# A change to a kernel

A Trainium2 kernel in Tile. Each change is traced through the code before it is run; then its result is given, and at the end why.

## The inputs

From the reference program:

~~~python
D_MODEL = 1024
BATCH = 1
SEQ = 256
DEPTH = 1
HEAD_DIM = 64
N_HEADS_DIL = 8
N_HEADS_RET = 8
W_DIL = N_HEADS_DIL * HEAD_DIM
W_RET = N_HEADS_RET * HEAD_DIM
MIX_WIDTH = W_DIL + W_RET
N_IN = 3 * W_DIL + 4 * W_RET
IN_SPLITS = (W_DIL, 2 * W_DIL, 3 * W_DIL, 3 * W_DIL + W_RET, 3 * W_DIL + 2 * W_RET, 3 * W_DIL + 3 * W_RET)
DILATED_PATTERNS = ((128, 1), (512, 4), (2048, 16))
BAND_BLOCK = 128
ROPE_THETA = 500000.0
ROT_DIM = HEAD_DIM // 4
RET_THETA = 10000.0
RET_CHUNK = 128
N_MEM = 256
N_HEADS_MEM = 4
MEM_HEAD_DIM = D_MODEL // N_HEADS_MEM
N_EXPERTS = 32
TOP_K = 4
D_FF_EXPERT = D_MODEL
SWIGLU_LIMIT = 7.0
SWIGLU_ALPHA = 1.702
MOE_BLOCK = 256
LN_EPS = 1e-5
DEEPNORM_ALPHA = (2 * DEPTH) ** 0.25
DEEPNORM_BETA = (8 * DEPTH) ** -0.25
kernel_name = "hybrid_dilated_retention_moe_block"
~~~

The reference program's inputs, by name, type and shape:

~~~text
x: float32 [1, 256, 1024]
mem: float32 [1, 256, 1024]
w_in: float32 [1, 1024, 3584]
ret_norm_g: float32 [1, 8, 64]
w_out: float32 [1, 1024, 1024]
ln1_g: float32 [1, 1024]
ln1_b: float32 [1, 1024]
mem_wq: float32 [1, 1024, 1024]
mem_wk: float32 [1, 1024, 1024]
mem_wv: float32 [1, 1024, 1024]
mem_wo: float32 [1, 1024, 1024]
ln2_g: float32 [1, 1024]
ln2_b: float32 [1, 1024]
router_w: float32 [1, 1024, 32]
router_b: float32 [1, 32]
w_gate: float32 [1, 32, 1024, 1024]
b_gate: float32 [1, 32, 1024]
w_up: float32 [1, 32, 1024, 1024]
b_up: float32 [1, 32, 1024]
w_down: float32 [1, 32, 1024, 1024]
b_down: float32 [1, 32, 1024]
ln3_g: float32 [1, 1024]
ln3_b: float32 [1, 1024]
~~~

## The kernel

This version passes the check below.

~~~python
from contextlib import ExitStack
import numpy as np
import concourse.bass as bass
import concourse.tile as tile
from concourse import mybir
from concourse.masks import make_identity
F32 = mybir.dt.float32
F32R = mybir.dt.float32r
BF16 = mybir.dt.bfloat16
I32 = mybir.dt.int32
U32 = mybir.dt.uint32
AF = mybir.ActivationFunctionType
ALU = mybir.AluOpType
AX = mybir.AxisListType
PSUM = bass.MemoryType.PSUM
P = 128
S = 256
D = 1024
NE = 32
NPAIR = NE // 2
CAP = 64
KC = D // P
N8 = 21
N4 = 7
AHEAD = 3
NLOOP = 4
SHIFT = 10000
WARM0 = 9
EPS = 1e-5
ALPHA = 2.0 ** 0.25
LIMIT = 7.0
SWI = 1.702
QA, KA, VA, QR, KR, VR, GR = range(7)
def host_consts():
    def rope(theta, half):
        inv = (1.0 / (np.float32(theta) ** (np.arange(half, dtype=np.float32) / np.float32(half)))).astype(np.float32)
        ang = np.arange(S, dtype=np.float32)[:, None] * inv[None, :]
        c, s = np.cos(ang).astype(np.float32), np.sin(ang).astype(np.float32)
        return np.concatenate([c, -s, s], axis=1)
    rot = np.concatenate([rope(500000.0, 8), rope(10000.0, 32)], axis=1)
    rot = rot.reshape(2, P, 120).transpose(1, 0, 2).reshape(P, 240)
    q = np.arange(P)[:, None]
    dist = P + q - np.arange(S)[None, :]
    n = (dist <= 128).astype(np.float64) + (dist % 4 == 0) + (dist % 16 == 0)
    n = np.where(dist >= 0, n, 0.0)
    mask = np.where(n > 0, np.log(np.maximum(n, 1.0)), -1e30)
    lg = np.log1p(-(2.0 ** (-5.0 - np.arange(8))))
    diff = np.arange(S)[None, :] - np.arange(P)[:, None]
    decay = np.where(diff[:, None, :] >= 0,
                     np.exp(lg[None, :, None] * np.maximum(diff, 0)[:, None, :]), 0.0) * 0.125
    up = (np.arange(P)[:, None] < np.arange(P)[None, :])
    return {
        "c_att": np.ascontiguousarray(np.concatenate([rot, mask], axis=1), dtype=np.float32),
        "c_decay": np.ascontiguousarray(decay, dtype=np.float32),
        "c_upper": np.ascontiguousarray(up, dtype=np.float32),
    }
def bcast_row(ap, n):
    return bass.AP(tensor=ap.tensor, offset=ap.offset, ap=[[0, P], [1, n]])
def hybrid_block(tc, I, out, dbg=None):
    with ExitStack() as ctx:
        _body(tc, tc.nc, ctx, I, out, dbg or {})
def _body(tc, nc, ctx, I, out, dbg):
    const = ctx.enter_context(tc.tile_pool(name="const", bufs=1))
    p8 = ctx.enter_context(tc.tile_pool(name="p8", bufs=N8))
    p4 = ctx.enter_context(tc.tile_pool(name="p4", bufs=N4))
    sm = ctx.enter_context(tc.tile_pool(name="sm", bufs=2))
    mm = ctx.enter_context(tc.tile_pool(name="mm", bufs=3, space=PSUM))
    tr = ctx.enter_context(tc.tile_pool(name="tr", bufs=2, space=PSUM))
    manual = ExitStack()
    manual.enter_context(tc.manual_schedule())
    live = [0]
    reserve = [0]
    def tile8(shape, dt=F32, weight=False):
        live[0] += 1
        assert live[0] <= N8, live
        if not weight and reserve[0]:
            reserve[0] -= 1
        return p8.tile([P] + shape, dt, name="t8", tag="t8")
    def free8(n=1, keep=0):
        live[0] -= n
        reserve[0] += keep
    def tile4(shape, dt=F32):
        return p4.tile([P] + shape, dt, name="t4", tag="t4")
    def mm_tile():
        return mm.tile([P, 1024], F32, name="mm", tag="mm")
    def tr_tile():
        return tr.tile([P, 512], F32, name="tr", tag="tr")
    def tr4():
        return tr_tile().rearrange("p (c s) -> p c s", c=4)
    def dump(name, ap):
        if name in dbg:
            nc.gpsimd.dma_start(out=dbg[name], in_=ap)
    def split(h, l, src):
        nc.scalar.copy(out=h, in_=src)
        nc.vector.tensor_sub(out=l, in0=src, in1=h.bitcast(F32))
    tok = [slice(0, P), slice(P, S)]
    half = [slice(0, 512), slice(512, 1024)]
    chunks = []
    def block_view(w, c0):
        return w.rearrange("(k p) d -> p k d", p=P)[:, :, c0:c0 + 512]
    def add_block(w, c0, halves=(0, 1)):
        for i in halves:
            chunks.append(block_view(w, c0)[:, 4 * i:4 * i + 4, :])
    w_in = I["w_in"][0]
    blocks = []
    for j in (QA, KA, QR, KR, VA, VR, GR):
        add_block(w_in, 512 * j)
    for i in range(2):
        for c in range(2):
            add_block(I["w_out"][0], 512 * c, (i,))
    add_block(I["mem_wk"][0], 0)
    add_block(I["mem_wk"][0], 512)
    add_block(I["mem_wq"][0], 0)
    add_block(I["mem_wq"][0], 512)
    add_block(I["mem_wv"][0], 0)
    add_block(I["mem_wv"][0], 512)
    for i in range(2):
        for c in range(2):
            add_block(I["mem_wo"][0], 512 * c, (i,))
    NPRE = len(chunks)
    def rows(n, e, kk):
        return I[n][0, e].rearrange("(k p) d -> p k d", p=P)[:, 2 * kk:2 * kk + 2, :]
    for pr in range(NPAIR):
        for n in ("w_gate", "w_up", "w_down"):
            for kk in range(4):
                for e in range(2):
                    chunks.append(rows(n, 2 * pr + e, kk))
    del chunks[-16:]
    def add_cols(n, c0, cn, *parts):
        for ks in parts:
            vs = [I[n][0, NE - 2 + e].rearrange("(k p) d -> p k d", p=P)[:, ks[0]:ks[-1], c0:c0 + cn] for e in range(2)]
            chunks.extend([(vs, [(a - ks[0], b - ks[0]) for a, b in zip(ks, ks[1:])]), None])
    for c in range(2):
        add_cols("w_up", 512 * c, 512, (0, 4), (4, 8))
    add_cols("w_down", 0, 512, (0, 4), (4, 6, 8))
    add_cols("w_down", 512, 256, (0, 4, 8))
    add_cols("w_down", 768, 256, (0, 4, 6, 8))
    wt = []
    def load_next():
        src = chunks[len(wt)]
        if isinstance(src, tuple):
            ts = [tile8(list(v.shape[1:]), weight=True) for v in src[0]]
            wt.extend(ts)
            for k0, k1 in src[1]:
                for t, v in zip(ts, src[0]):
                    nc.sync.dma_start(out=t[:, k0:k1, :], in_=v[:, k0:k1, :])
            return
        t = tile8(list(src.shape[1:]), weight=True)
        wt.append(t)
        nc.sync.dma_start(out=t, in_=src)
    def pump(upto=None):
        while len(wt) < len(chunks) and live[0] + reserve[0] + isinstance(chunks[len(wt)], tuple) < N8 and (upto is None or len(wt) < upto):
            load_next()
    nsplit = [0]
    ready = {}
    def do_split(weight=True):
        n = nsplit[0]
        nsplit[0] += 1
        c, j = divmod(n, 2)
        if c >= NPRE:
            return
        while len(wt) <= c:
            load_next()
        w = tile8([2, 2, 512], F32R, weight=weight)
        split(w[:, 0], w[:, 1], wt[c][:, 2 * j:2 * j + 2, :])
        if j == 1:
            free8()
        ready[n] = (w[:, 0], w[:, 1])
    used = [0]
    kept = [0]
    def step(keep=False):
        n = used[0]
        used[0] += 1
        if not keep:
            free8(kept[0])
            kept[0] = 0
        kept[0] += 1
        while nsplit[0] <= n + AHEAD:
            do_split(not keep)
        pump()
        return ready.pop(n)
    at = {}
    def when(n, *fs):
        at.setdefault(n, []).extend(fs)
    def run_at(n):
        for f in at.pop(n, ()):
            f()
    def mm3(ps, lh, ll, rh, rl, start, stop):
        nc.tensor.matmul(ps, lh, rh, start=start, stop=False)
        nc.tensor.matmul(ps, lh, rl, start=False, stop=False)
        nc.tensor.matmul(ps, ll, rh, start=False, stop=stop)
    def nat_step(ps, a, w, k0, ts=(0, 1)):
        for t in ts:
            for k in range(2):
                kk = k0 + k
                mm3(ps[:, t, :], a[0][:, kk, tok[t]], a[1][:, kk, tok[t]], w[0][:, k, :], w[1][:, k, :],
                    kk == 0, kk == KC - 1)
    def t_step(ps, a, w, k0):
        for k in range(2):
            kk = k0 + k
            for c in range(4):
                cs = slice(c * P, (c + 1) * P)
                mm3(ps[:, c, :], w[0][:, k, cs], w[1][:, k, cs], a[0][:, kk, :], a[1][:, kk, :],
                    kk == 0 and c % 2 == 0, kk == KC - 1 and c % 2 == 1)
    def block(kind, a):
        ps = mm_tile()
        ps = ps.rearrange("p (t d) -> p t d", t=2) if kind is nat_step else ps.rearrange("p (c s) -> p c s", c=4)
        for i in range(4):
            kind(ps, a, step(), 2 * i)
            run_at(used[0] - 1)
        return ps
    x_raw = tile8([KC, S])
    xs = (tile8([KC, S], F32R), tile8([KC, S], F32R))
    decay = tile8([8, S])
    att = tile4([1008])
    js = [slice(2 * j, 2 * j + 2) for j in range(4)]
    w_first = [tile8([4, 512], weight=True) for _ in range(2)]
    wt.extend(w_first)
    def load_x(k):
        nc.sync.dma_start(out=x_raw[:, k, :], in_=I["xT"][:, k, :])
    def load_w(c, k):
        nc.sync.dma_start(out=w_first[c][:, k, :], in_=chunks[c][:, k, :])
    def split_x(k, h=nc.scalar.copy):
        h(out=xs[0][:, k, :], in_=x_raw[:, k, :])
        nc.vector.tensor_sub(out=xs[1][:, k, :], in0=x_raw[:, k, :], in1=xs[0][:, k, :].bitcast(F32))
    for k in (slice(0, 1), slice(1, 2), js[1]):
        load_x(k)
        load_w(0, k)
    for j in range(2):
        load_x(js[2 + j])
        load_w(1, js[j])
    ones = const.tile([P, P], BF16, name="ones")
    nc.vector.memset(ones, 1.0)
    def warm(n):
        pt = tr4()
        for i in range(n):
            nc.tensor.matmul(pt, ones, ones[:, None, :].to_broadcast([P, 4, P]), start=(i == 0), stop=(i == n - 1))
    warm(WARM0)
    load_next()
    nc.sync.dma_start(out=att[:, 0:496], in_=I["c_att"])
    nc.sync.dma_start(out=att[:, 496:1008], in_=bcast_row(I["ret_norm_g"], 512))
    reserve[0] = 7
    pump()
    nc.sync.dma_start(out=decay, in_=I["c_decay"])
    rot = att[:, 0:240].rearrange("p (t d) -> p t d", t=2)
    mask = att[:, 240:496]
    retg = att[:, 496:1008]
    ident = const.tile([P, P], F32, name="ident")
    make_identity(nc, ident)
    half_neg = const.tile([P, 8], F32, name="half_neg")
    nc.gpsimd.memset(half_neg, -0.5)
    w = tile8([2, 2, 512], F32R, weight=True)
    for k in range(2):
        k1 = slice(k, k + 1)
        split_x(k1, nc.vector.tensor_copy)
        split(w[:, 0, k1], w[:, 1, k1], w_first[0][:, k1, :])
    ready[0] = (w[:, 0], w[:, 1])
    nsplit[0] = 1
    split_x(js[1])
    do_split()
    split_x(js[2])
    do_split()
    split_x(js[3])
    free8()
    def rsqrt_eps(o, var, n):
        nc.vector.tensor_scalar_add(out=o, in0=var, scalar1=EPS)
        nc.gpsimd.tensor_tensor(out=o, in0=o, in1=half_neg[:, :n], op=ALU.pow)
    T = {}
    def rotate(ps, dst, t, c0, hf, add):
        n = 2 * hf
        c = rot[:, t, c0:c0 + hf]
        s = rot[:, t, c0 + hf:c0 + 3 * hf]
        ab = tile4([2, 512])
        a = ab[:, 0, 0:8 * n].rearrange("p (h d) -> p h d", h=8)
        b = ab[:, 1, 0:8 * n].rearrange("p (h d) -> p h d", h=8)
        v = ps.rearrange("p (h d) -> p h d", d=64)
        o = dst.rearrange("p (h d) -> p h d", d=64)
        nc.vector.tensor_tensor(out=a.rearrange("p h (a d) -> p h a d", a=2),
                                in0=v[:, :, 0:n].rearrange("p h (a d) -> p h a d", a=2),
                                in1=c[:, None, None, :].to_broadcast([P, 8, 2, hf]), op=ALU.mult)
        nc.vector.tensor_tensor(out=b[:, :, 0:hf], in0=v[:, :, hf:n],
                                in1=s[:, None, 0:hf].to_broadcast([P, 8, hf]), op=ALU.mult)
        nc.vector.tensor_tensor(out=b[:, :, hf:n], in0=v[:, :, 0:hf],
                                in1=s[:, None, hf:n].to_broadcast([P, 8, hf]), op=ALU.mult)
        add.tensor_tensor(out=o[:, :, 0:n], in0=a, in1=b, op=ALU.add)
    def rotated(name, dil):
        ps = T.pop("ps")
        T[name] = tile4([2, 512])
        for t in range(2):
            if dil:
                nc.scalar.copy(out=T[name][:, t, :], in_=ps[:, t, :])
                rotate(ps[:, t, :], T[name][:, t, :], t, 0, 8, nc.vector)
            else:
                rotate(ps[:, t, :], T[name][:, t, :], t, 24, 32, nc.gpsimd)
    def to_t(name, o, i):
        if o not in T:
            T[o] = tile8([2, 4, S])
        for t in range(2):
            pt = tr4()
            for c in range(4):
                nc.tensor.transpose(pt[:, c, :], T[name][:, t, c * P:(c + 1) * P], ident)
            nc.scalar.copy(out=T[o][:, i, :, tok[t]], in_=pt)
    def dil_scores(t, g):
        nk = P * (t + 1)
        qk = T["qk_a"]
        ps = mm_tile()[:, 0:4 * nk].rearrange("p (h k) -> p h k", h=4)
        r = slice(g * 64, g * 64 + 64)
        for i in range(4):
            nc.tensor.matmul(ps[:, i, :], qk[r, 0, i, tok[t]], qk[r, 1, i, 0:nk],
                             start=(i % 2 == 0 if t else i == 0), stop=(i % 2 == 1 if t else i == 3))
        s = tile4([4, nk])
        st = sm.tile([P, 12], F32, name="st", tag="st", bufs=3)
        m = mask[:, S - nk:S]
        nc.vector.scalar_tensor_tensor(out=s, in0=ps, scalar=0.125, in1=m[:, None, :].to_broadcast([P, 4, nk]),
                                       op0=ALU.mult, op1=ALU.add)
        nc.vector.tensor_reduce(out=st[:, 0:4], in_=s, axis=AX.X, op=ALU.max, negate=True)
        T["s", t, g] = s, st
    def dil_exp(t, g):
        s, st = T["s", t, g]
        for i in range(4):
            nc.scalar.activation(out=s[:, i, :], in_=s[:, i, :], func=AF.Exp, bias=st[:, i:i + 1],
                                 accum_out=st[:, 4 + i:5 + i])
    def dil_norm(t, g):
        s, st = T["s", t, g]
        nc.vector.reciprocal(out=st[:, 8:12], in_=st[:, 4:8])
        nc.vector.tensor_tensor(out=s, in0=s, in1=st[:, 8:12].unsqueeze(2).to_broadcast([P, 4, P * (t + 1)]),
                                op=ALU.mult)
    def dil_t(t, g):
        if ("pT", g) not in T:
            T["pT", g] = tile8([4, 384])
        s, st = T["s", t, g]
        for kt in range(t + 1):
            pt = tr4()
            for i in range(4):
                nc.tensor.transpose(pt[:, i, :], s[:, i, kt * P:(kt + 1) * P], ident)
            c0 = (t if kt == 0 else 2) * P
            nc.scalar.copy(out=T["pT", g][:, :, c0:c0 + P], in_=pt)
    def ret_scores(g):
        sT = T["sT", g] = tile8([4, 384])
        qk = T["qk_r"]
        p0 = mm_tile().rearrange("p (h k) -> p h k", h=4)
        p1 = tr4()
        r = slice(g * 64, g * 64 + 64)
        for i in range(4):
            nc.tensor.matmul(p0[:, i, :], qk[r, 1, i, 0:P], qk[r, 0, i, :], start=(i % 2 == 0), stop=(i % 2 == 1))
        for i in range(4):
            nc.tensor.matmul(p1[:, i, :], qk[r, 1, i, P:S], qk[r, 0, i, P:S], start=(i == 0), stop=(i == 3))
        nc.vector.tensor_tensor(out=sT[:, :, 0:S], in0=p0, in1=decay[:, g::2, :], op=ALU.mult)
        nc.vector.tensor_tensor(out=sT[:, :, S:384], in0=p1, in1=decay[:, g::2, 0:P], op=ALU.mult)
    def values(i):
        if i == 0:
            T["v"] = tile8([2, 2, 512])
        nc.scalar.copy(out=T["v"][:, i], in_=T.pop("ps"))
    def dil_out(g):
        v = T["v"]
        po = mm_tile()[:, 0:512].rearrange("p (c s) -> p c s", c=2)
        for i in range(2):
            for e in range(2):
                hd = 4 * g + 2 * i + e
                r = slice(e * 64, e * 64 + 64)
                vs = slice(hd * 64, hd * 64 + 64)
                pT = T["pT", e]
                nc.tensor.matmul(po[r, i, :], v[:, 0, 0, vs], pT[:, hd // 2, 0:S], start=(i == 0), stop=False)
                nc.tensor.matmul(po[r, i, P:S], v[:, 0, 1, vs], pT[:, hd // 2, S:384],
                                 start=False, stop=(i == 1))
        if g == 0:
            T["mix"] = (tile8([KC, S], F32R), tile8([KC, S], F32R))
        mix = T["mix"]
        split(mix[0][:, 2 * g:2 * g + 2, :], mix[1][:, 2 * g:2 * g + 2, :], po)
    def ret_out(t):
        v = T["v"]
        pr = mm_tile()[:, 0:512]
        for hd in range(8):
            hs = slice(hd * 64, hd * 64 + 64)
            sg = T["sT", hd % 2][:, hd // 2]
            nc.tensor.matmul(pr[:, hs], sg[:, tok[t]], v[:, 1, 0, hs], start=(hd == 0), stop=(t == 0 and hd == 7))
            if t:
                nc.tensor.matmul(pr[:, hs], sg[:, S:384], v[:, 1, 1, hs], start=False, stop=(hd == 7))
        pr3 = pr.rearrange("p (h d) -> p h d", d=64)
        if t == 0:
            T["r1"] = tile4([2, 8, 64])
        r1 = T["r1"][:, t]
        st = sm.tile([P, 24], F32, name="rst", tag="rst")
        nc.vector.tensor_reduce(out=st[:, 0:8], in_=pr3, axis=AX.X, op=ALU.add)
        nc.vector.tensor_scalar_mul(out=st[:, 0:8], in0=st[:, 0:8], scalar1=1.0 / 64)
        nc.vector.tensor_tensor(out=r1, in0=pr3, in1=st[:, 0:8].unsqueeze(2).to_broadcast([P, 8, 64]),
                                op=ALU.subtract)
        T["r", t] = r1, st
    def ret_var(t):
        r1, st = T["r", t]
        r2 = tile4([8, 64])
        nc.scalar.activation(out=r2, in_=r1, func=AF.Square)
        nc.vector.tensor_reduce(out=st[:, 8:16], in_=r2, axis=AX.X, op=ALU.add)
        nc.vector.tensor_scalar_mul(out=st[:, 8:16], in0=st[:, 8:16], scalar1=1.0 / 64)
        rsqrt_eps(st[:, 16:24], st[:, 8:16], 8)
    def ret_scale(t):
        r1, st = T["r", t]
        nc.vector.tensor_tensor(out=r1, in0=r1, in1=st[:, 16:24].unsqueeze(2).to_broadcast([P, 8, 64]),
                                op=ALU.mult)
        r1f = r1.rearrange("p h d -> p (h d)")
        nc.gpsimd.tensor_tensor(out=r1f, in0=r1f, in1=retg, op=ALU.mult)
    def gates():
        gps = T.pop("ps")
        gr = T["gr"] = tile4([2, 512])
        nc.scalar.activation(out=gr, in_=gps, func=AF.Sigmoid)
        nc.vector.tensor_tensor(out=gr, in0=gr, in1=gps, op=ALU.mult)
    def ret_gate(t):
        r1f = T["r", t][0].rearrange("p h d -> p (h d)")
        nc.vector.tensor_tensor(out=r1f, in0=r1f, in1=T["gr"][:, t, :], op=ALU.mult)
    def ret_t(t):
        r1f = T["r", t][0].rearrange("p h d -> p (h d)")
        mix = T["mix"]
        pt = tr4()
        for c in range(4):
            nc.tensor.transpose(pt[:, c, :], r1f[:, c * P:(c + 1) * P], ident)
        split(mix[0][:, 4:8, tok[t]], mix[1][:, 4:8, tok[t]], pt)
    when(5, lambda: to_t("qa", "qk_a", 0))
    when(9, lambda: to_t("ka", "qk_a", 1))
    when(10, lambda: dil_scores(1, 0))
    when(11, lambda: dil_exp(1, 0), lambda: dil_scores(0, 0))
    when(12, lambda: dil_exp(0, 0), lambda: dil_norm(1, 0))
    when(13, lambda: to_t("qr", "qk_r", 0), lambda: dil_norm(0, 0))
    when(14, lambda: dil_t(1, 0), lambda: dil_scores(1, 1))
    when(15, lambda: dil_t(0, 0), lambda: dil_exp(1, 1))
    when(16, lambda: dil_scores(0, 1), lambda: dil_norm(1, 1))
    when(17, lambda: to_t("kr", "qk_r", 1), lambda: dil_exp(0, 1), lambda: free8())
    when(18, lambda: dil_norm(0, 1), lambda: ret_scores(0))
    when(19, lambda: dil_t(1, 1), lambda: ret_scores(1), lambda: free8(2, 2))
    when(20, lambda: dil_t(0, 1))
    when(22, lambda: dil_out(0))
    when(23, lambda: dil_out(1), lambda: free8(2))
    when(24, lambda: ret_out(0))
    when(25, lambda: ret_var(0), lambda: ret_out(1))
    when(26, lambda: ret_var(1), lambda: ret_scale(0), lambda: free8(3, 2))
    when(27, lambda: ret_scale(1))
    for name, f in (("qa", lambda: rotated("qa", True)), ("ka", lambda: rotated("ka", True)),
                    ("qr", lambda: rotated("qr", False)), ("kr", lambda: rotated("kr", False)),
                    ("va", lambda: values(0)), ("vr", lambda: values(1)), ("gr", gates)):
        T["ps"] = block(nat_step, xs)
        f()
    free8(2)
    mixs = T["mix"]
    x_nat = tile8([2, D])
    nc.sync.dma_start(out=x_nat, in_=I["x"].rearrange("(t p) d -> p t d", p=P))
    xn = [x_nat[:, t, :] for t in range(2)]
    m_raw = tile8([KC, S])
    nc.sync.dma_start(out=m_raw, in_=I["memT"])
    def ln_params(i):
        g, b = tile4([D]), tile4([D])
        for t, n in ((g, "g"), (b, "b")):
            nc.sync.dma_start(out=t, in_=bcast_row(I[f"ln{i}_{n}"], D))
        return g, b
    ms = (tile8([KC, S], F32R), tile8([KC, S], F32R))
    reserve[0] += 1
    def split_m(j):
        nc.scalar.copy(out=ms[0][:, js[j], :], in_=m_raw[:, js[j], :])
        nc.gpsimd.tensor_sub(out=ms[1][:, js[j], :], in0=m_raw[:, js[j], :], in1=ms[0][:, js[j], :].bitcast(F32))
    class Norm:
        def __init__(self, o, g, b):
            self.o, self.g, self.b = o, g, b
            self.bs = sm.tile([P, 2, 4, 6], F32, name="bs", tag="bs")
            self.mv = sm.tile([P, 2, 4], F32, name="mv", tag="mv")
        def take(self, t, c, ps):
            y = self.o[t][:, half[c]]
            nc.vector.scalar_tensor_tensor(out=y, in0=y, scalar=ALPHA, in1=ps,
                                           op0=ALU.mult, op1=ALU.add)
            nc.vector.bn_stats(out=self.bs[:, t, c, :], in_=y)
        def stats(self, t, cs):
            for q in range(cs.start // 256, cs.stop // 256):
                nc.vector.bn_stats(out=self.bs[:, t, q, :], in_=self.o[t][:, 256 * q:256 * q + 256])
        def rstd(self, t, n=2):
            mv = self.mv[:, t, :]
            nc.vector.bn_aggr(out=mv[:, 0:2], in_=self.bs[:, t, 0:n])
            rsqrt_eps(mv[:, 2:3], mv[:, 1:2], 1)
        def plain(self, t):
            mv = self.mv[:, t, :]
            nc.vector.tensor_scalar(out=mv[:, 3:4], in0=mv[:, 0:1], scalar1=mv[:, 2:3], scalar2=-1.0,
                                    op0=ALU.mult, op1=ALU.mult)
            for c in range(2):
                y = self.o[t][:, half[c]]
                nc.scalar.activation(out=y, in_=y, func=AF.Identity, scale=mv[:, 2:3], bias=mv[:, 3:4])
        def center(self, t):
            for c in range(2):
                y = self.o[t][:, half[c]]
                nc.vector.scalar_tensor_tensor(out=y, in0=y, scalar=self.mv[:, t, 0:1], in1=self.g[:, half[c]],
                                               op0=ALU.subtract, op1=ALU.mult)
        def scale(self, t, each=None):
            for c in range(2):
                y = self.o[t][:, half[c]]
                nc.vector.scalar_tensor_tensor(out=y, in0=y, scalar=self.mv[:, t, 2:3], in1=self.b[:, half[c]],
                                               op0=ALU.mult, op1=ALU.add)
                if each:
                    each(t, c)
        def finish(self, t, each=None):
            self.rstd(t, 4)
            self.center(t)
            self.scale(t, each)
    def pair_blocks(a, before_last):
        pss = [mm_tile().rearrange("p (t d) -> p t d", t=2) for _ in range(2)]
        for c in range(2):
            for i in range(2):
                nat_step(pss[c], a, step(), 2 * i)
                run_at(used[0] - 1)
        before_last()
        return pss
    for j in range(4):
        when(32 + j, lambda j=j: split_m(j))
    when(29, lambda: ret_gate(0), lambda: ret_gate(1))
    when(30, lambda: ret_t(0))
    when(31, lambda: ret_t(1))
    g1, b1 = ln_params(1)
    pss = pair_blocks(mixs, lambda: None)
    n1 = Norm(xn, g1, b1)
    for c in range(2):
        for i in range(2):
            nat_step(pss[c], mixs, step(), 4 + 2 * i)
            run_at(used[0] - 1)
        for t in range(2):
            n1.take(t, c, pss[c][:, t, :])
            if c:
                n1.rstd(t)
    dump("mixT", mixs[0].bitcast(F32))
    free8(3)
    x1s = (tile8([KC, S], F32R), tile8([KC, S], F32R))
    def x1_t(t):
        for j in range(2):
            pt = tr4()
            for c in range(4):
                nc.tensor.transpose(pt[:, c, :], xn[t][:, (4 * j + c) * P:(4 * j + c + 1) * P], ident)
            split(x1s[0][:, 4 * j:4 * j + 4, tok[t]], x1s[1][:, 4 * j:4 * j + 4, tok[t]], pt)
    kmT = tile8([KC, S])
    qmT = tile8([KC, S])
    reserve[0] = 1
    def ln1(t):
        n1.center(t)
        n1.scale(t)
    when(36, lambda: ln1(0))
    when(37, lambda: ln1(1))
    when(39, lambda: x1_t(0))
    when(41, lambda: x1_t(1))
    def keep_t(o, c):
        nc.scalar.copy(out=o[:, 4 * c:4 * c + 4, :], in_=T.pop("ps"))
    def mem_scores(g):
        ps = mm_tile().rearrange("p (t h m) -> p t h m", t=2, h=2)
        st = sm.tile([P, 12], F32, name="mst", tag="mst")
        for t in range(2):
            for h in range(2):
                for j in range(2):
                    dc = 4 * g + 2 * h + j
                    nc.tensor.matmul(ps[:, t, h, :], qmT[:, dc, tok[t]], kmT[:, dc, :],
                                     start=(h == 0 and j == 0), stop=(h == 1 and j == 1))
        nc.vector.tensor_reduce(out=st[:, 0:4], in_=ps.rearrange("p t h m -> p (t h) m"), axis=AX.X, op=ALU.max,
                                negate=True)
        nc.vector.tensor_scalar_mul(out=st[:, 0:4], in0=st[:, 0:4], scalar1=0.0625)
        T["ms", g] = ps, st
    def mem_exp(g):
        ps, st = T["ms", g]
        s = tile4([4, S])
        psv = ps.rearrange("p t h m -> p (t h) m")
        for i in range(4):
            nc.scalar.activation(out=s[:, i, :], in_=psv[:, i, :], func=AF.Exp, bias=st[:, i:i + 1],
                                 scale=0.0625, accum_out=st[:, 4 + i:5 + i])
        T["ms", g] = s, st
    def mem_norm(g):
        s, st = T["ms", g]
        nc.vector.reciprocal(out=st[:, 8:12], in_=st[:, 4:8])
        nc.vector.tensor_tensor(out=s, in0=s, in1=st[:, 8:12].unsqueeze(2).to_broadcast([P, 4, S]), op=ALU.mult)
    def mem_t(g):
        s = T["ms", g][0]
        pmT = T["pm", g] = tile4([2, 2, S])
        for t in range(2):
            pt = tr4()
            for h in range(2):
                for j in range(2):
                    nc.tensor.transpose(pt[:, 2 * h + j, :], s[:, 2 * t + h, j * P:(j + 1) * P], ident)
            nc.scalar.copy(out=pmT[:, :, :, tok[t]], in_=pt.rearrange("p (h j) s -> p h j s", h=2))
    def mem_out(g):
        if g == 0:
            T["c"] = (tile8([KC, S], F32R), tile8([KC, S], F32R))
        cs_, pmT = T["c"], T["pm", g]
        ps = mm_tile().rearrange("p (c s) -> p c s", c=4)
        for c in range(4):
            for j in range(2):
                nc.tensor.matmul(ps[:, c, :], vm[:, j, (4 * g + c) * P:(4 * g + c + 1) * P], pmT[:, c // 2, j, :],
                                 start=(c % 2 == 0 and j == 0), stop=(c % 2 == 1 and j == 1))
        split(cs_[0][:, 4 * g:4 * g + 4, :], cs_[1][:, 4 * g:4 * g + 4, :], ps)
    P2 = []
    when(51, lambda: P2.extend(ln_params(2)))
    when(49, lambda: mem_scores(0))
    when(50, lambda: mem_exp(0))
    when(51, lambda: mem_norm(0))
    when(53, lambda: mem_t(0), lambda: mem_scores(1))
    when(54, lambda: mem_exp(1), lambda: free8(2))
    when(55, lambda: mem_norm(1))
    when(57, lambda: mem_t(1))
    when(58, lambda: mem_out(0))
    for a, o in ((ms, kmT), (x1s, qmT)):
        for c in range(2):
            T["ps"] = block(t_step, a)
            keep_t(o, c)
    free8(2)
    vm = tile8([2, D])
    reserve[0] = 2
    for c in range(2):
        ps = block(nat_step, ms)
        nc.scalar.copy(out=vm[:, :, half[c]], in_=ps)
    free8(2)
    reserve[0] = 0
    rw = sm.tile([P, 2 * P], F32, name="oh", tag="oh", bufs=1).rearrange("p (k e) -> p k e", k=KC)
    nc.sync.dma_start(out=rw, in_=I["router_w"][0].rearrange("(k p) e -> p k e", p=P))
    rb = const.tile([P, NE], F32, name="rb")
    nc.sync.dma_start(out=rb, in_=bcast_row(I["router_b"], NE))
    gb = const.tile([P, 2, KC], F32, name="gb")
    nc.sync.dma_start(out=gb, in_=I["ln2_cols"])
    upper_f = tile4([P])
    nc.sync.dma_start(out=upper_f, in_=I["c_upper"])
    upper = const.tile([P, P], BF16, name="upper")
    nc.gpsimd.tensor_copy(out=upper, in_=upper_f)
    ones_f = const.tile([P, P], F32, name="ones_f")
    nc.gpsimd.memset(ones_f, 1.0)
    iota = const.tile([P, CAP], F32, name="iota")
    nc.gpsimd.iota(iota, pattern=[[1, CAP]], base=-SHIFT, channel_multiplier=0, allow_small_or_imprecise_dtypes=True)
    sel_id = const.tile([P, NE], F32, name="sel_id")
    for j in range(4):
        nc.gpsimd.tensor_copy(out=sel_id[32 * j:32 * j + 32, :], in_=ident[32 * j:32 * j + 32, 32 * j:32 * j + 32])
    rs = const.tile([P, 2, NE], F32, name="rs")
    cb = const.tile([P, NE], F32, name="cb")
    def router_sums():
        t = tile4([KC, NE])
        for j, o in ((1, t), (0, rw)):
            nc.gpsimd.tensor_tensor(out=o, in0=rw, in1=gb[:, j, :].unsqueeze(2).to_broadcast([P, KC, NE]), op=ALU.mult)
            nc.vector.tensor_reduce(out=rs[:, j, :], in_=o.rearrange("p k e -> p e k"), axis=AX.X, op=ALU.add)
    def router_const():
        pr = tr_tile()[:, 0:2 * NE]
        nc.tensor.matmul(pr, ones_f, rs.rearrange("p j e -> p (j e)"), start=True, stop=True)
        nc.vector.tensor_tensor(out=cb, in0=pr[:, NE:2 * NE], in1=rb, op=ALU.add)
        nc.vector.scalar_tensor_tensor(out=rw, in0=pr[:, None, 0:NE].to_broadcast([P, KC, NE]), scalar=-1.0 / D,
                                       in1=rw, op0=ALU.mult, op1=ALU.add)
    braw = tile4([D])
    for j, n in enumerate(("b_gate", "b_down", "b_up")):
        nc.sync.dma_start(out=braw[32 * j:32 * j + 32, :], in_=I[n][0])
    when(60, router_sums)
    when(62, router_const)
    when(61, lambda: mem_out(1), lambda: free8())
    pss = pair_blocks(T["c"], lambda: None)
    cs_ = T["c"]
    bias = tile4([D], F32R)
    g2, b2 = P2
    n2 = Norm(xn, g2, b2)
    lg = const.tile([P, 2, NE], F32, name="lg")
    v8 = const.tile([P, 2, 8], F32, name="v8")
    i8 = const.tile([P, 2, 8], U32, name="i8")
    f4 = const.tile([P, 2, 4], F32, name="f4")
    e4 = const.tile([P, 2, 4], F32, name="e4")
    se = const.tile([P, 4], F32, name="se")
    eq = tile4([2, 4, NE])
    G = const.tile([P, 2, NE], F32, name="G")
    selb = const.tile([P, 2, NE], BF16, name="selb")
    posm = const.tile([P, 2, NE], F32, name="posm")
    cnt = const.tile([P, NE], F32, name="cnt")
    def z_t(t, c):
        if c == 0:
            T["zt", t] = tile4([KC, P])
        pt = tr4()
        for i in range(4):
            nc.tensor.transpose(pt[:, i, :], xn[t][:, (4 * c + i) * P:(4 * c + i + 1) * P], ident)
        nc.scalar.copy(out=T["zt", t][:, 4 * c:4 * c + 4, :], in_=pt)
    def logits(t, c):
        if c == 0:
            T["pl", t] = mm_tile()[:, 0:NE]
        for k in range(4 * c, 4 * c + 4):
            nc.tensor.matmul(T["pl", t], T["zt", t][:, k, :], rw[:, k, :], start=(k == 0), stop=(k == KC - 1))
    def top(t):
        nc.vector.scalar_tensor_tensor(out=lg[:, t, :], in0=T["pl", t], scalar=n2.mv[:, t, 2:3], in1=cb,
                                       op0=ALU.mult, op1=ALU.add)
        nc.vector.max(out=v8[:, t, :], in_=lg[:, t, :])
        nc.vector.max_index(out=i8[:, t, :], in_max=v8[:, t, :], in_values=lg[:, t, :])
        nc.vector.tensor_scalar_add(out=f4[:, t, :], in0=i8[:, t, 0:4], scalar1=-float(SHIFT))
        nc.vector.tensor_tensor(out=eq[:, t], in0=iota[:, None, 0:NE].to_broadcast([P, 4, NE]),
                                in1=f4[:, t, :].unsqueeze(2).to_broadcast([P, 4, NE]), op=ALU.is_equal)
        with nc.allow_low_precision("0 or 1"):
            nc.vector.tensor_reduce(out=selb[:, t, :], in_=eq[:, t].rearrange("p j e -> p e j"), axis=AX.X, op=ALU.add)
    def bias_parts():
        for r in (0, 64):
            nc.scalar.copy(out=bias[r:r + 32, :], in_=braw[r:r + 32, :])
            nc.vector.tensor_sub(out=bias[r + 32:r + 64, :], in0=braw[r:r + 32, :], in1=bias[r:r + 32, :].bitcast(F32))
    ws = [[step(keep=c + i > 0) for i in range(2)] for c in range(2)]
    for c in range(2):
        for i in range(2):
            nat_step(pss[c], cs_, ws[c][i], 4 + 2 * i, (0,))
        n2.take(0, c, pss[c][:, 0, :])
        if c == 0:
            bias_parts()
    n2.rstd(0)
    for i in range(2):
        nat_step(pss[0], cs_, ws[0][i], 4 + 2 * i, (1,))
    n2.take(1, 0, pss[0][:, 1, :])
    for i in range(2):
        nat_step(pss[1], cs_, ws[1][i], 4 + 2 * i, (1,))
        z_t(0, i)
    z_t(1, 0)
    free8(2 + kept[0])
    pump()
    n2.take(1, 1, pss[1][:, 1, :])
    logits(0, 0)
    z_t(1, 1)
    logits(0, 1)
    n2.plain(0)
    logits(1, 0)
    logits(1, 1)
    n2.rstd(1)
    top(0)
    n2.plain(1)
    top(1)
    warm(7)
    pp = tr_tile()[:, 0:96].rearrange("p (a e) -> p a e", e=NE)
    nc.tensor.matmul(pp[:, 0, :], upper, selb[:, 0, :], start=True, stop=False)
    nc.tensor.matmul(pp[:, 1, :], ones, selb[:, 0, :], start=False, stop=False)
    nc.tensor.matmul(pp[:, 2, :], ones, selb[:, 0, :], start=False, stop=False)
    nc.tensor.matmul(pp[:, 1, :], upper, selb[:, 1, :], start=False, stop=False)
    nc.tensor.matmul(pp[:, 2, :], ones, selb[:, 1, :], start=False, stop=True)
    nc.vector.scalar_tensor_tensor(out=posm, in0=selb, scalar=-float(SHIFT), in1=pp[:, 0:2, :],
                                   op0=ALU.mult, op1=ALU.add)
    nc.scalar.copy(out=cnt, in_=pp[:, 2, :])
    warm(4)
    def weights():
        nc.vector.tensor_tensor(out=e4, in0=v8[:, :, 0:4], in1=v8[:, :, 0:1].to_broadcast([P, 2, 4]), op=ALU.subtract)
        nc.scalar.activation(out=e4, in_=e4, func=AF.Exp)
        nc.vector.tensor_reduce(out=se[:, 0:2], in_=e4, axis=AX.X, op=ALU.add)
        nc.vector.reciprocal(out=se[:, 2:4], in_=se[:, 0:2])
        nc.vector.tensor_tensor(out=e4, in0=e4, in1=se[:, 2:4].unsqueeze(2).to_broadcast([P, 2, 4]), op=ALU.mult)
        eqf = eq.rearrange("p t j e -> p (t j) e")
        nc.vector.tensor_tensor(out=eqf, in0=eqf, in1=e4.rearrange("p t j -> p (t j)").unsqueeze(2)
                                .to_broadcast([P, 8, NE]), op=ALU.mult)
        nc.vector.tensor_reduce(out=G, in_=eq.rearrange("p t j e -> p t e j"), axis=AX.X, op=ALU.add)
    def spread(a):
        return a.unsqueeze(3).to_broadcast([P, 2, 2, CAP])
    def masks(pos):
        oh = sm.tile([P, 2 * P], F32, name="oh", tag="oh", bufs=1).rearrange("p (t s) -> p t s", t=2)
        nc.vector.tensor_tensor(out=oh.rearrange("p t (e s) -> p t e s", e=2), in0=spread(pos),
                                in1=iota[:, None, None, :].to_broadcast([P, 2, 2, CAP]), op=ALU.is_equal)
        return oh
    def pick(selc):
        selt = sm.tile([P, 2, CAP], F32R, name="selt", tag="selt", bufs=1)
        nc.vector.tensor_copy(out=selt, in_=selc.unsqueeze(2).to_broadcast([P, 2, CAP]))
        return selt
    def gather(oh, xg=None):
        xg = tile4([KC, P]) if xg is None else xg
        for j in range(2):
            px = tr4()
            for c in range(4):
                ds_ = slice((4 * j + c) * P, (4 * j + c + 1) * P)
                for t in range(2):
                    nc.tensor.matmul(px[:, c, :], xn[t][:, ds_], oh[:, t, :], start=(c == 0 and t == 0),
                                     stop=(c == 3 and t == 1))
            for c in range(4):
                k = 4 * j + c
                nc.scalar.activation(out=xg[:, k, :], in_=px[:, c, :], func=AF.Identity, scale=gb[:, 0, k:k + 1],
                                     bias=gb[:, 1, k:k + 1])
        return xg
    def back(oh, gw):
        po = tr_tile()[:, 0:S]
        pw = tr_tile()[:, 0:2]
        for t in range(2):
            nc.tensor.transpose(po[:, tok[t]], oh[:, t, :], ident)
        for t in range(2):
            nc.tensor.matmul(pw, oh[:, t, :], gw[:, t, :], start=(t == 0), stop=(t == 1))
        ohT = sm.tile([P, S + 1], F32, name="ohT", tag="ohT", bufs=1)
        nc.scalar.copy(out=ohT[:, 0:S], in_=po)
        for e in range(2):
            r = slice(CAP * e, CAP * e + CAP)
            nc.scalar.copy(out=ohT[r, S:S + 1], in_=pw[r, e:e + 1])
        return ohT
    def scaled(o, ps, ohT):
        nc.scalar.activation(out=o, in_=ps, func=AF.Identity, scale=ohT[:, S:S + 1])
    def pair_mm(ps, lhs, w, kk, c, first, last):
        for k in range(2):
            for e in range(2):
                r = slice(64 * e, 64 * e + 64)
                nc.tensor.matmul(ps[r, half[c]], lhs[:, 2 * kk + k, r], w(e, k),
                                 start=(first and k == 0), stop=(last and k == 1))
    def biased(selt, j):
        ps = mm_tile()
        r = slice(64 * j, 64 * j + 64)
        sl = selt[r].rearrange("p e s -> p (e s)")
        for c in range(2):
            nc.tensor.matmul(ps[:, half[c]], sl, bias[r, half[c]], start=True, stop=False)
        return ps
    def ff(xg, selt, j, get, mid=None):
        ps = biased(selt, j)
        for kk in range(4):
            w = get()
            for c in range(2):
                pair_mm(ps, xg, lambda e, k: w[e][:, k, half[c]], kk, c, False, kk == 3)
            free8(2)
            if kk == 0 and mid:
                mid()
        return ps
    def gate(ps, g=None):
        g = tile4([D]) if g is None else g
        nc.vector.tensor_scalar_min(out=ps, in0=ps, scalar1=LIMIT)
        nc.scalar.activation(out=g, in_=ps, func=AF.Sigmoid, scale=SWI)
        nc.vector.tensor_tensor(out=g, in0=ps, in1=g, op=ALU.mult)
        return g
    def swiglu(ps, g, cs=(0, 1)):
        for c in cs:
            p = ps[:, half[c]]
            nc.vector.tensor_scalar(out=p, in0=p, scalar1=LIMIT, scalar2=-LIMIT, op0=ALU.min, op1=ALU.max)
            nc.vector.scalar_tensor_tensor(out=g[:, half[c]], in0=p, scalar=1.0, in1=g[:, half[c]],
                                           op0=ALU.add, op1=ALU.mult)
        return g
    def h_t(u, hT=None, cs=(0, 1)):
        hT = tile4([KC, P]) if hT is None else hT
        for j in cs:
            ph = tr4()
            for c in range(4):
                nc.tensor.transpose(ph[:, c, :], u[:, (4 * j + c) * P:(4 * j + c + 1) * P], ident)
            nc.scalar.copy(out=hT[:, 4 * j:4 * j + 4, :], in_=ph)
        return hT
    def down(hT, get, ohT, o=None, mid=None):
        ps = mm_tile()
        for kk in range(4):
            w = get()
            for c in range(2):
                pair_mm(ps, hT, lambda e, k: w[e][:, k, half[c]], kk, c, kk == 0, kk == 3)
            free8(2)
            if kk == 1 and mid:
                mid()
        o = tile4([D]) if o is None else o
        scaled(o, ps, ohT)
        return o
    def scatter(o, ohT, cs=half, after=None):
        for c in cs:
            for t in range(2):
                py = tr_tile()[:, 0:c.stop - c.start]
                nc.tensor.matmul(py, ohT[:, tok[t]], o[:, c], start=True, stop=True)
                nc.vector.tensor_tensor(out=y[t][:, c], in0=y[t][:, c], in1=py, op=ALU.add)
                if after:
                    after(t, c)
    wpos = [NPRE]
    def stream_get():
        pump()
        n = wpos[0]
        wpos[0] += 2
        while len(wt) < n + 2:
            load_next()
        return wt[n], wt[n + 1]
    def static_masks(pr):
        return masks(posm[:, :, 2 * pr:2 * pr + 2])
    def static_pick(pr):
        return pick(sel_id[:, 2 * pr:2 * pr + 2])
    def static_back(oh, pr):
        return back(oh, G[:, :, 2 * pr:2 * pr + 2])
    y = []
    def init_y():
        y.extend(tile4([D]) for t in range(2))
        for t in range(2):
            nc.vector.tensor_tensor(out=y[t], in0=xn[t], in1=g2, op=ALU.mult)
            nc.vector.tensor_tensor(out=y[t], in0=y[t], in1=b2, op=ALU.add)
    def add_bias():
        gt = tile4([S])
        for t in range(2):
            pg = tr_tile()
            nc.tensor.transpose(pg[0:NE, 0:P], G[:, t, :], ident)
            nc.scalar.copy(out=gt[32:64, tok[t]], in_=pg[0:NE, 0:P])
        for t in range(2):
            for c in range(2):
                pb = tr_tile()
                nc.tensor.matmul(pb, gt[32:64, tok[t]], braw[32:64, half[c]], start=True, stop=True)
                nc.vector.scalar_tensor_tensor(out=y[t][:, half[c]], in0=y[t][:, half[c]], scalar=ALPHA, in1=pb,
                                               op0=ALU.mult, op1=ALU.add)
    ni = const.tile([P, 4], F32, name="ni")
    ni32 = const.tile([P, 1], I32, name="ni32")
    back_by = const.tile([P, 3 * NPAIR], F32, name="back_by")
    def tables():
        nc.vector.tensor_reduce(out=ni[:, 0:1], in_=cnt, axis=AX.X, op=ALU.max)
        for r in range(1, 4):
            nc.vector.tensor_scalar(out=ni[:, r:r + 1], in0=ni[:, 0:1], scalar1=float(CAP * r) + 0.5,
                                    scalar2=float(NPAIR), op0=ALU.is_gt, op1=ALU.mult)
        nc.vector.tensor_reduce(out=ni[:, 0:1], in_=ni[:, 1:4], axis=AX.X, op=ALU.add)
        nc.vector.tensor_copy(out=ni32, in_=ni[:, 0:1])
        for r in range(3):
            nc.gpsimd.memset(back_by[:, NPAIR * r:NPAIR * r + NPAIR], -float(CAP * (r + 1)))
    def extra():
        with tc.For_i(0, n_extra, 1) as i:
            pr = i % NPAIR
            pst = const.tile([P, 2, 2], F32, name="pst")
            gst = const.tile([P, 2, 2], F32, name="gst")
            sst = const.tile([P, 2], F32, name="sst")
            by = const.tile([P, 1], F32, name="by")
            nc.vector.tensor_copy(out=by, in_=back_by[:, bass.ds(i, 1)])
            nc.vector.tensor_scalar_add(out=pst, in0=posm[:, :, bass.ds(pr * 2, 2)], scalar1=by)
            nc.vector.tensor_copy(out=gst, in_=G[:, :, bass.ds(pr * 2, 2)])
            nc.vector.tensor_copy(out=sst, in_=sel_id[:, bass.ds(pr * 2, 2)])
            ta, tb = [tile8([D], weight=True) for _ in range(2)]
            ws = [tile8([2, D], weight=True) for _ in range(NLOOP)]
            as_t = lambda a: a.rearrange("p (k s) -> p k s", k=KC)
            oh = masks(pst)
            selt = pick(sst)
            xg = gather(oh, as_t(ta))
            ohT = back(oh, gst)
            count = [0]
            def getter(n):
                def get():
                    kk, j = count[0] % 4, 2 * (count[0] % (NLOOP // 2))
                    count[0] += 1
                    for e in range(2):
                        src = I[n][0, bass.ds(pr * 2 + e, 1)].rearrange("o k d -> (o k) d")
                        nc.sync.dma_start(out=ws[j + e], in_=src.rearrange("(k p) d -> p k d", p=P)
                                          [:, 2 * kk:2 * kk + 2, :])
                    return ws[j:j + 2]
                return get
            g = gate(ff(xg, selt, 0, getter("w_gate")), tb)
            u = swiglu(ff(xg, selt, 1, getter("w_up")), g)
            scatter(down(h_t(u, as_t(ta)), getter("w_down"), ohT, tb), ohT, after=n3.stats)
    LN3 = {}
    def load_rows():
        LN3["rows"] = tile4([D])
        for j, n in enumerate("gb"):
            nc.sync.dma_start(out=LN3["rows"][32 * j:32 * j + 1, :], in_=I[f"ln3_{n}"])
        reserve[0] = 1
    def spread_rows():
        LN3["gb"] = tile8([2, D])
        for j in range(2):
            for c in range(2):
                pt = tr_tile()
                r = slice(32 * j, 32 * j + 1)
                nc.tensor.matmul(pt, ones_f[r, :], LN3["rows"][r, half[c]], start=True, stop=True)
                nc.scalar.copy(out=LN3["gb"][:, j, half[c]], in_=pt)
    prev = None
    oh = static_masks(0)
    selt = static_pick(0)
    xg = gather(oh)
    for pr in range(NPAIR - 1):
        if pr == NPAIR - 4:
            load_rows()
        ps = ff(xg, selt, 0, stream_get, (lambda: scatter(*prev)) if pr else None)
        if pr == 0:
            weights()
            init_y()
        g = gate(ps)
        ohT = static_back(oh, pr)
        oh = static_masks(pr + 1)
        u = swiglu(ff(xg, selt, 1, stream_get), g)
        xg, selt = gather(oh), static_pick(pr + 1)
        prev = (down(h_t(u), stream_get, ohT, mid={0: add_bias, NPAIR - 3: spread_rows}.get(pr)), ohT)
        if pr == 0:
            tables()
    n_extra = nc.values_load(ni32[0:1, 0:1], min_val=0, max_val=3 * NPAIR)
    g = gate(ff(xg, selt, 0, stream_get, lambda: scatter(*prev)))
    def cols_mm(ps, lhs, w, k0, j0):
        for k in range(4):
            for e in range(2):
                r = slice(64 * e, 64 * e + 64)
                nc.tensor.matmul(ps[r, :], lhs[:, k0 + k, r], w[e][:, j0 + k, :],
                                 start=(k0 + k == 0 and lhs is not xg), stop=(k0 + k == KC - 1))
    ohT = static_back(oh, NPAIR - 1)
    ps = biased(selt, 1)
    hT = tile4([KC, P])
    for c in range(2):
        for i in range(2):
            cols_mm(ps[:, half[c]], xg, stream_get(), 4 * i, 0)
            free8(2)
            if (c, i) == (1, 0):
                h_t(g, hT, (0,))
        swiglu(ps, g, (c,))
    h_t(g, hT, (1,))
    n3 = Norm(y, LN3["gb"][:, 0, :], LN3["gb"][:, 1, :])
    o = tile4([D])
    o_v = out.rearrange("(t p) d -> p t d", p=P)
    for c0, n in ((0, 512), (512, 256), (768, 256)):
        cs = slice(c0, c0 + n)
        ps = mm_tile()[:, 0:n]
        for k0 in range(0, KC, 4):
            if k0 == 0 or n == 512:
                w = stream_get()
                free8(2)
            cols_mm(ps, hT, w, k0, k0 % (2048 // n))
        scaled(o[:, cs], ps, ohT)
        scatter(o, ohT, (cs,), n3.stats)
    manual.close()
    extra()
    for t in range(2):
        n3.finish(t, each=lambda t, c: (nc.sync, nc.scalar)[c].dma_start(out=o_v[:, t, half[c]],
                                                                         in_=y[t][:, half[c]]))
_INS = ["x", "xT", "memT", "w_in", "ret_norm_g", "w_out", "ln1_g", "ln1_b", "mem_wq", "mem_wk", "mem_wv", "mem_wo",
        "ln2_g", "ln2_b", "router_w", "router_b", "w_gate", "b_gate", "w_up", "b_up", "w_down", "b_down",
        "ln3_g", "ln3_b"]
def host_layout(inputs):
    a = {n: np.ascontiguousarray(np.asarray(inputs[n])) for n in inputs if n not in ("x", "mem")}
    x = np.asarray(inputs["x"])[0]
    mem = np.asarray(inputs["mem"])[0]
    a["x"] = np.ascontiguousarray(x)
    a["xT"] = np.ascontiguousarray(x.T.reshape(KC, P, S).transpose(1, 0, 2))
    a["memT"] = np.ascontiguousarray(mem.T.reshape(KC, P, S).transpose(1, 0, 2))
    a["ln2_cols"] = np.ascontiguousarray(
        np.stack([np.asarray(inputs[n]).reshape(KC, P).T for n in ("ln2_g", "ln2_b")], axis=1))
    a.update(host_consts())
    return a
def kernel(**inputs):
    import concourse.bacc as _bacc
    from concourse.bass_utils import run_bass_kernel_spmd as _run
    a = host_layout(inputs)
    nc = _bacc.Bacc("TRN2", target_bir_lowering=False, num_devices=1)
    arrays, aps = {}, {}
    for n in sorted(a):
        arrays[f"in_{n}_dram"] = a[n]
        aps[n] = nc.dram_tensor(f"in_{n}_dram", a[n].shape, mybir.dt.from_np(a[n].dtype), kind="ExternalInput").ap()
    o = nc.dram_tensor("out_0_dram", (1, S, D), F32, kind="ExternalOutput").ap()
    with tile.TileContext(nc) as tc:
        hybrid_block(tc, aps, o[0])
    r = _run(nc, [arrays], core_ids=[0])
    return r.results[0]["out_0_dram"]
~~~

## The check

Each version is built for the chip and then run in the instruction-level simulator with its race detector on. The run must end, and the outputs must be finite and agree with the reference within bounds. A version can fail by a data race, a semaphore race, a deadlock, NaN or inf, wrong values, a read of memory that it has not written, or a refusal by the build. The simulator fills memory that was never written with NaN and refuses most reads of bytes that still belong to an earlier tile. Tile gives a tile its slot at its first write; tiles of one tag take their slots in the order in which the code first writes them, while other ready work may be reordered; a deadlock over slots is found when the kernel is built. The race detector takes semaphore waits and drains, with what follows from them, as order. Queue order serves between TensorE's matmuls and transposes, except in the row-tile case below; on another engine it does not order a compute instruction's write after an earlier compute instruction's read, whatever the distance. It also counts as data races, when nothing orders them, two engines on one PSUM bank and 32-partition quadrant, reads included; two matmuls from different row tiles of one tiling mode into one bank and quadrant; and two Pool instructions in which different Q7 cores both read or both write the same 16 partitions, the cores being counted from each operand's start partition. A wait on an engine's compute instruction covers its earlier compute instructions. Most reads of SBUF or PSUM bytes last written under another tensor's name are refused, padding included.

## Change 1, to the kernel above

~~~diff
--- before.py
+++ after.py
@@ -20,8 +20,8 @@
 NPAIR = NE // 2
 CAP = 64
 KC = D // P
-N8 = 21
-N4 = 7
+N8 = 22
+N4 = 6
 AHEAD = 3
 NLOOP = 4
 SHIFT = 10000
@@ -623,7 +623,7 @@
     sel_id = const.tile([P, NE], F32, name="sel_id")
     for j in range(4):
         nc.gpsimd.tensor_copy(out=sel_id[32 * j:32 * j + 32, :], in_=ident[32 * j:32 * j + 32, 32 * j:32 * j + 32])
-    rs = const.tile([P, 2, NE], F32, name="rs")
+    rs = sm.tile([P, S + 1], F32, name="ohT", tag="ohT", bufs=1)[:, 0:2 * NE].rearrange("p (j e) -> p j e", j=2)
     cb = const.tile([P, NE], F32, name="cb")
     def router_sums():
         t = tile4([KC, NE])
@@ -637,8 +637,8 @@
         nc.vector.scalar_tensor_tensor(out=rw, in0=pr[:, None, 0:NE].to_broadcast([P, KC, NE]), scalar=-1.0 / D,
                                        in1=rw, op0=ALU.mult, op1=ALU.add)
     braw = tile4([D])
-    for j, n in enumerate(("b_gate", "b_down", "b_up")):
-        nc.sync.dma_start(out=braw[32 * j:32 * j + 32, :], in_=I[n][0])
+    for j, n in enumerate(("b_gate", "b_up")):
+        nc.sync.dma_start(out=braw[64 * j:64 * j + 32, :], in_=I[n][0])
     when(60, router_sums)
     when(62, router_const)
     when(61, lambda: mem_out(1), lambda: free8())
@@ -653,7 +653,7 @@
     f4 = const.tile([P, 2, 4], F32, name="f4")
     e4 = const.tile([P, 2, 4], F32, name="e4")
     se = const.tile([P, 4], F32, name="se")
-    eq = tile4([2, 4, NE])
+    eqs = []
     G = const.tile([P, 2, NE], F32, name="G")
     selb = const.tile([P, 2, NE], BF16, name="selb")
     posm = const.tile([P, 2, NE], F32, name="posm")
@@ -671,6 +671,9 @@
         for k in range(4 * c, 4 * c + 4):
             nc.tensor.matmul(T["pl", t], T["zt", t][:, k, :], rw[:, k, :], start=(k == 0), stop=(k == KC - 1))
     def top(t):
+        if t == 0:
+            eqs.append(tile4([2, 4, NE]))
+        eq = eqs[0]
         nc.vector.scalar_tensor_tensor(out=lg[:, t, :], in0=T["pl", t], scalar=n2.mv[:, t, 2:3], in1=cb,
                                        op0=ALU.mult, op1=ALU.add)
         nc.vector.max(out=v8[:, t, :], in_=lg[:, t, :])
@@ -724,6 +727,7 @@
     nc.scalar.copy(out=cnt, in_=pp[:, 2, :])
     warm(4)
     def weights():
+        eq = eqs[0]
         nc.vector.tensor_tensor(out=e4, in0=v8[:, :, 0:4], in1=v8[:, :, 0:1].to_broadcast([P, 2, 4]), op=ALU.subtract)
         nc.scalar.activation(out=e4, in_=e4, func=AF.Exp)
         nc.vector.tensor_reduce(out=se[:, 0:2], in_=e4, axis=AX.X, op=ALU.add)
@@ -853,20 +857,25 @@
         return back(oh, G[:, :, 2 * pr:2 * pr + 2])
     y = []
     def init_y():
-        y.extend(tile4([D]) for t in range(2))
+        y.extend((tile4([D]), g2))
         for t in range(2):
             nc.vector.tensor_tensor(out=y[t], in0=xn[t], in1=g2, op=ALU.mult)
+        for t in range(2):
             nc.vector.tensor_tensor(out=y[t], in0=y[t], in1=b2, op=ALU.add)
     def add_bias():
-        gt = tile4([S])
+        bd = tile4([D])
+        for c in range(2):
+            nc.scalar.dma_start(out=bd[32 * c:32 * c + NE, 0:512], in_=I["b_down"][0][:, half[c]])
         for t in range(2):
             pg = tr_tile()
             nc.tensor.transpose(pg[0:NE, 0:P], G[:, t, :], ident)
-            nc.scalar.copy(out=gt[32:64, tok[t]], in_=pg[0:NE, 0:P])
+            for c in range(2):
+                nc.scalar.copy(out=bd[32 * c:32 * c + NE, 512 + P * t:512 + P * t + P], in_=pg[0:NE, 0:P])
         for t in range(2):
             for c in range(2):
                 pb = tr_tile()
-                nc.tensor.matmul(pb, gt[32:64, tok[t]], braw[32:64, half[c]], start=True, stop=True)
+                r = slice(32 * c, 32 * c + NE)
+                nc.tensor.matmul(pb, bd[r, 512 + P * t:512 + P * t + P], bd[r, 0:512], start=True, stop=True)
                 nc.vector.scalar_tensor_tensor(out=y[t][:, half[c]], in0=y[t][:, half[c]], scalar=ALPHA, in1=pb,
                                                op0=ALU.mult, op1=ALU.add)
     ni = const.tile([P, 4], F32, name="ni")
@@ -915,23 +924,23 @@
             scatter(down(h_t(u, as_t(ta)), getter("w_down"), ohT, tb), ohT, after=n3.stats)
     LN3 = {}
     def load_rows():
-        LN3["rows"] = tile4([D])
+        gb3 = LN3["gb"] = tile8([2, D])
         for j, n in enumerate("gb"):
-            nc.sync.dma_start(out=LN3["rows"][32 * j:32 * j + 1, :], in_=I[f"ln3_{n}"])
-        reserve[0] = 1
+            nc.sync.dma_start(out=gb3[0:1, j, :], in_=I[f"ln3_{n}"])
     def spread_rows():
-        LN3["gb"] = tile8([2, D])
+        gb3 = LN3["gb"]
         for j in range(2):
             for c in range(2):
                 pt = tr_tile()
-                r = slice(32 * j, 32 * j + 1)
-                nc.tensor.matmul(pt, ones_f[r, :], LN3["rows"][r, half[c]], start=True, stop=True)
-                nc.scalar.copy(out=LN3["gb"][:, j, half[c]], in_=pt)
+                nc.tensor.matmul(pt, ones_f[0:1, :], gb3[0:1, j, half[c]], start=True, stop=True)
+                nc.scalar.copy(out=gb3[:, j, half[c]], in_=pt)
     prev = None
     oh = static_masks(0)
     selt = static_pick(0)
     xg = gather(oh)
     for pr in range(NPAIR - 1):
+        if pr == NPAIR - 5:
+            reserve[0] = 1
         if pr == NPAIR - 4:
             load_rows()
         ps = ff(xg, selt, 0, stream_get, (lambda: scatter(*prev)) if pr else None)
~~~

### Trace

1. The diff, in order.
 - `N8` 21→22 and `N4` 7→6: slot counts of tags t8 and t4.
 - `rs`: moves from const to a 64-column slice of an `sm` tile, tag ohT, bufs=1.
 - `braw`: loads only b_gate (rows 0-31) and b_up (rows 64-95).
 - `eq`: created inside `top(0)`, kept in `eqs`, reread in `weights`.
 - `init_y`: y[1] becomes g2 in place, and the loop is split in two.
 - `add_bias`: new t4 tile `bd`, ACT-queue DMAs of b_down halves to rows 0-31 and 32-63, copies of G transposed to both row groups, matmuls from r = 32c.
 - `load_rows`/`spread_rows`: the rows go straight into row 0 of a t8 tile, spread in place; `reserve[0] = 1` moves to pr = 11.

2. Does the space fit? t8 is at most 8192 B: 22 × 8192 = 180224. t4 is at most 4096 B: 6 × 4096 = 24576. Together 204800.
 Const, padded to 32 B: ones 256, ident 512, half_neg 32, rb 128, gb 64, upper 256, ones_f 512, iota 256, sel_id 128, cb 128, lg 256, v8 64, i8 64, f4 32, e4 32, se 32, G 256, selb 128, posm 256, cnt 128, ni 32, ni32 32, back_by 192, pst/gst/sst/by 128. That is 3904.
 sm: st 192, rst 192, bs 384, mv 64, mst 128, oh 1024, selt 512, ohT 1056. That is 3552.
 The total is 212256 against about 212,800 (the Trainium skill's page on SBUF gives about 208 KiB usable). It fits with about 550 B left, which is narrow.

3. Is t4 ever over 6 live in program order? Early: at the end of step 11, att, s(1,0), s(0,0), qr and one `ab` make 5; a second `ab` makes 6. qa ended at step 5 and ka at step 9. At step 16: att, s(1,1), kr, s(0,1) make 4. At steps 27-28: att ends with `ret_scale(1)`, then r1, gr, g1, b1.
 Memory part: at step 54, g2, b2, pm0 and s1 make 4; at step 57 pm1 makes 5, and s1 ends. At step 60: g2, b2, pm1, braw and the router `t` make 5. `upper_f` ended with its Pool copy.

4. Router part: `bias` is first written in `bias_parts`, which is now also the last reader of `braw`. Then g2, b2, bias, zt0, zt1 make 5. `top(0)` runs after `logits(1, 1)`, so the zt tiles are already read. There g2, b2, bias, eq make 4, and xg makes 5. Creating eq late matches its first write, so it adds no holder.

5. Expert part, pr = 0: after `weights()` eq is done. y0 makes bias, g2, b2, xg, y0 = 5, and b2 ends. `gate` gives y0, y1, bias, xg, g = 5. The next `gather` follows the up product, so the old xg is read out: y0, y1, bias, g, xg' = 5, and hT makes 6. g ends with its transposes. At kk == 1 `add_bias` writes bd: y0, y1, bias, xg', hT, bd = 6. bd ends before `o`, which makes 6 at most.
 Middle trip pr = 7: y0, y1, bias, xg, o, with o ended by the scatter at kk == 0 before `gate` writes g. Peak 6 again at hT.
 Last pair: y0, y1, bias, xg, g, hT = 6, then `o` comes after xg and g end. LN3 rows no longer hold t4. No cycle over t4 slots.

6. Can t8 break its assertion? `pump` fills to N8 minus reserve, so one more slot becomes one more prefetched weight and the headroom is unchanged. At pr = 11 reserve becomes 1; live is at most 20 at that moment, since each `stream_get` use frees two, and `pump` then stops at 21. At the start of pr = 12 the last `free8(2)` leaves at most 19, so gb3 makes 20 and returns reserve to 0. Tuple chunks start at an even index and need two slots, which `pump` tests. In `extra`, six tiles join x_nat and gb3. Closed.

7. rs: `router_sums` at step 60 writes all 64 columns, and `router_const` at step 62 reads them through "p j e -> p (j e)", steps 32 and 1, contiguous. The next tag-ohT tile is in `back`, at pr = 0, after that matmul in program order. It writes its own columns 0-256 before `scaled` or `scatter` reads them. The slot wait covers the reuse.

8. braw: are rows 32-63 read while unwritten? `bias_parts` reads r = 0 and 64, 32 rows each; the b_down reader has gone. b_gate stays at 0 and b_up at 64. The subtract has both inputs starting in one quadrant and writes bias rows 32-63 and 96-127. `router_sums` does not touch braw. Clean.

9. init_y: trip t=0 computes y0 = xn0·g2 before trip t=1 overwrites g2 with xn1·g2. In the former single loop the same order held; the split only moves the b2 additions. Is g2 wanted later? `n2.g` is used only by `center`, which n2 never calls; gather uses gb. The in-place write has identical element positions. y[1] is then a full [P, 1024] tile, fully written.

10. add_bias values: b_down[0] is [32, 1024]; c=0 puts columns 0-511 in rows 0-31, c=1 columns 512-1023 in rows 32-63. Each pg copy lands at columns 512+128t in the same row groups. pb = Gᵀ-slice times b_down half c, K = 32, contraction over experts in equal order. Correct for y[t] half c. DMA and copies touch disjoint columns, and both are under bd's name before the matmuls.

11. Row tiles in one PSUM bank? The c=0 matmul is row tile 0 and c=1 row tile 1. Each pb is its own tr tile, and tr has two slots of one bank. Adjacent matmuls thus take different banks. The next use of a bank waits for VectorE's read of the earlier pb, which itself waited on that matmul. The Trainium skill's PSUM page names exactly this hazard for one bank; here the read stands between. The pg banks are read by both ACT copies before pb reuses them.

12. Does the DMA on ACT's queue stall something it needs? For its slot it waits for release of an earlier t4 holder, whose readers precede it in program order, such as g's transposes. It does no cast, transpose or PSUM access, and is legal on HWDGE.

13. gb3: the DMAs write row 0 for both j. Each matmul reads `gb3[0:1, j, half[c]]`, then the ACT copy overwrites all 128 rows of the same columns from pt, so it must wait for that matmul. Later matmuls read other columns. All four blocks are written before n3 reads; row 0 gets the same value back. K = 1 at partition 0 on both operands is legal.

14. Weighed: nothing found fails. The riskiest points are the SBUF margin of about 550 B and the t4 peaks of exactly six. The peak with bd is closed by g's last transposes in `h_t`, before `mid()` runs at kk == 1. The riskiest new access is the in-place spread over gb3, closed by `nc.scalar.copy(out=gb3[:, j, half[c]], in_=pt)` depending on its matmul. The forecast is a pass.

Verdict before the run: it passes the check (chance of passing: 88 in 100).

### Result

The version passed the check.

## Why change 1 passed

A near version deadlocked:

~~~text
DeadlockException: Deadlock detected!
Tile t4_2332 (needed by I-2337, InstTensorCopy from kernel.py::872) is waiting for a slot of tag 't4' (without tag= or offset=, a tile's tag is its name) of pool 'p4' (bufs=6); all of that tag's slots are held by t4_1603, t4_1921, t4_2189, t4_2265, t4_2294, t4_2333.
[cut]
~~~

From that version to this one:

~~~diff
--- before.py
+++ after.py
@@ -864,15 +864,17 @@
             nc.vector.tensor_tensor(out=y[t], in0=y[t], in1=b2, op=ALU.add)
     def add_bias():
-        gt = tile4([S])
         bd = tile4([D])
-        nc.scalar.dma_start(out=bd[0:NE, :], in_=I["b_down"][0])
+        for c in range(2):
+            nc.scalar.dma_start(out=bd[32 * c:32 * c + NE, 0:512], in_=I["b_down"][0][:, half[c]])
         for t in range(2):
             pg = tr_tile()
             nc.tensor.transpose(pg[0:NE, 0:P], G[:, t, :], ident)
-            nc.scalar.copy(out=gt[0:NE, tok[t]], in_=pg[0:NE, 0:P])
+            for c in range(2):
+                nc.scalar.copy(out=bd[32 * c:32 * c + NE, 512 + P * t:512 + P * t + P], in_=pg[0:NE, 0:P])
         for t in range(2):
             for c in range(2):
                 pb = tr_tile()
-                nc.tensor.matmul(pb, gt[0:NE, tok[t]], bd[0:NE, half[c]], start=True, stop=True)
+                r = slice(32 * c, 32 * c + NE)
+                nc.tensor.matmul(pb, bd[r, 512 + P * t:512 + P * t + P], bd[r, 0:512], start=True, stop=True)
                 nc.vector.scalar_tensor_tensor(out=y[t][:, half[c]], in0=y[t][:, half[c]], scalar=ALPHA, in1=pb,
                                                op0=ALU.mult, op1=ALU.add)
~~~

The tightest place is t4 with `N4 = 6` while `add_bias` runs inside pair 0's `down`, at `kk == 1`. Counted from the code, five tiles are live there: y0, y1 (the g2 tile, through `y.extend((tile4([D]), g2))`), bias, the next xg, and hT, whose `kk` 2 and 3 matmuls still follow. One slot remains, and it is free only because `h_t` has already transposed g.

The passing version takes that slot with one tile, `bd = tile4([D])`. The b_down halves sit in columns 0-511, and the copies of transposed G go to `512 + P * t` onward. The matmul reads both from rows `r`, so no second tile is needed.

The near version also had `gt = tile4([S])`. Its message says t4_2332 is needed by an `InstTensorCopy` while six tiles, t4_2333 among them, hold every slot. By the hunk header, line 872 of the near version is the copy into gt, so t4_2332 is gt, and t4_2333, created next, is bd. The DMA fills bd first, and bd is released only after matmuls that also read gt, while hT waits for later `down` matmuls. The message shows all slots of the tag held; here none of the holders can be released before gt is written, so the build finds a deadlock. The build of the near version gave no program.

The trace in hindsight. The deciding step is step 5: "y0, y1, bias, xg', hT, bd = 6". The recount gives the same six, and the near version's message likewise lists six holders, with gt as the seventh tile. Steps 3 and 4 also recount: peaks of 6 and 5. Step 2 adds up to 212256 B with about 550 B left. The run settles the doubts about the t4 peak, the narrow SBUF total and the in-place spread over gb3 for the build and the simulator. A run on a chip is not shown.

To carry over. When a pool loses a slot and a helper called in the middle of another routine creates tiles of that tag, count the tiles live at the call, those read afterwards included, and then add the new tiles that are live together, a single one included.
